# A change to a kernel

A Trainium2 kernel in raw Bass. Each change is traced through the code before it is run; then its result is given, and at the end why.

## The inputs

From the reference program:

~~~python
D_MODEL = 1024
BATCH = 1
SEQ = 1024
DEPTH = 1
DEC_BATCH = 8
DEC_SEQ = 1
PAST_LEN = 1024
PAGE_SIZE = 128
MIX_WIDTH = D_MODEL
HEAD_DIM = 64
CONV_A_WIDTH = MIX_WIDTH // 4
CONV_A_KERNEL = 31
H_DELTA = (3 * MIX_WIDTH) // (8 * HEAD_DIM)
H_FOX = (3 * MIX_WIDTH) // (8 * HEAD_DIM)
DELTA_WIDTH = H_DELTA * HEAD_DIM
FOX_WIDTH = H_FOX * HEAD_DIM
SHORT_CONV = 4
DELTA_CHUNK = 64
Q_BLOCK = 128
FORGET_BIAS_INIT = 2.0
D_FF = ((-(-8 * D_MODEL // 3) + 255) // 256) * 256
SPLITS = [
    CONV_A_WIDTH,
    2 * CONV_A_WIDTH,
    2 * CONV_A_WIDTH + 3 * DELTA_WIDTH,
    2 * CONV_A_WIDTH + 4 * DELTA_WIDTH,
    2 * CONV_A_WIDTH + 4 * DELTA_WIDTH + H_DELTA,
    2 * CONV_A_WIDTH + 4 * DELTA_WIDTH + 2 * H_DELTA,
    2 * CONV_A_WIDTH + 4 * DELTA_WIDTH + 2 * H_DELTA + 3 * FOX_WIDTH,
]
N_IN = SPLITS[-1] + H_FOX
kernel_name = 'hymba_conformer_gdn_fox_step'
~~~

The reference program's inputs, by name, type and shape:

~~~text
x_prompt: float32 [1, 1024, 1024]
x_sample: float32 [8, 1, 1024]
cache_k: float32 [1, 80, 128, 6, 64]
cache_v: float32 [1, 80, 128, 6, 64]
cache_logf: float32 [1, 80, 128, 6]
page_table: int32 [8, 8]
state_conv_a: float32 [1, 8, 30, 256]
state_conv_b: float32 [1, 8, 3, 1152]
state_delta: float32 [1, 8, 6, 64, 64]
w_in: float32 [1, 1024, 3218]
conv_a_w: float32 [1, 31, 256]
conv_a_b: float32 [1, 256]
ln_a_g: float32 [1, 256]
ln_a_b: float32 [1, 256]
conv_b_w: float32 [1, 4, 1152]
a_log: float32 [1, 6]
dt_bias: float32 [1, 6]
norm_b_g: float32 [1, 64]
f_bias: float32 [1, 6]
w_out: float32 [1, 1024, 1024]
g_pre_mix: float32 [1, 1024]
g_post_mix: float32 [1, 1024]
g_pre_ffn: float32 [1, 1024]
g_post_ffn: float32 [1, 1024]
w_gate: float32 [1, 1024, 2816]
w_up: float32 [1, 1024, 2816]
w_down: float32 [1, 2816, 1024]
~~~

## The kernel

This version passes the check below. Parts that the changes do not touch are left out, as marked.

~~~python
from contextlib import ExitStack
import concourse.bass as bass
import numpy as np
from concourse import mybir
F32 = mybir.dt.float32
F32R = mybir.dt.float32r
I32 = mybir.dt.int32
ALU = mybir.AluOpType
ACT = mybir.ActivationFunctionType
AX_X = mybir.AxisListType.X
P = 128
D = 1024
SEQ = 1024
NS = 8
T = SEQ + NS
KD = D // P
# ... lines 17 to 20 left out
HD = 64
H = 6
PAIRS = H // 2
DW = H * HD
# ... lines 25 to 29 left out
NC = SEQ // P
# ... lines 31 to 37 left out
NV = DW + 3 * H
FIRST_TILES = COL_BETA // P
QC_TILES = 2 * DW // P
NPROJ = FIRST_TILES + QC_TILES
T_A, T_GATE, T_QB, T_KB, T_VB, T_Z, T_QC, T_KC = 0, 2, 4, 7, 10, 13, 16, 19
# ... lines 43 to 52 left out
O_VTOK = O_CONST + 16640
O_PROJ = O_VTOK + 9 * NV * 4 + 24
O_H = O_PROJ + NPROJ * T * 4
O_W = O_H + 2 * KD * T * 4
O_END = 229344
COLS = KD * T * 4
# ... lines 59 to 72 left out
def semaphores(nc, ctx, *names):
    got = [nc.alloc_semaphore(n) for n in names]
    ctx.own.extend(got)
    return got
def constants(nc, m):
    off = O_CONST
# ... lines 79 to 114 left out
    at = nc.alloc_sbuf_tensor_at
# ... lines 116 to 121 left out
    off = past + 288
# ... lines 123 to 129 left out
def first_delta_tensors(nc, m):
    tile = [P, 2 * PAIRS, HD]
    size = 2 * PAIRS * HD * 4
    at = nc.alloc_sbuf_tensor_at
# ... lines 134 to 140 left out
    m.d_second_rows = at("d_second_rows", [P, 2, 2 * PAIRS, HD], F32, offset=O_PROJ + T_A * T * 4 + 3 * size)
    m.d_near = O_PROJ + T_A * T * 4 + 5 * size
    assert 5 * size <= (T_GATE - T_A) * T * 4
    m.d_far = O_W + 2 * size
    assert 2 * size <= 4096 and 2 * size <= T * 4
def output_weights(nc, m):
# ... lines 147 to 153 stand in the diff
    assert lo_at[3] + 4096 <= O_FOX
    m.o_hi = at("mo_o_hi", [P, KD, D], F32R, offset=far)
# ... lines 156 to 161 stand in the diff
    eng.dma_start(to, cache[0, bass.ds(page, 1)].rearrange("a t h d -> (a t) (h d)")).then_inc(signal, 16)
def load_pages(eng, m, cache, b, to, signal):
# ... lines 164 to 170 left out
def load_bias(eng, m, h, to, signal):
    line = m.c_dram[h * NC:(h + 1) * NC].rearrange("t p -> (t p)").unsqueeze(0)
    eng.dma_start(to[:], line.to_broadcast([P, SEQ])).then_inc(signal, 16)
class RowNorm:
    def __init__(self, nc, ctx, tag, off):
        at = nc.alloc_sbuf_tensor_at
        self.sums, self.mean, self.root, self.work = [
            at(f"{tag}_{t}", [P, NC + 1], F32, offset=off + n * 64) for n, t in enumerate(("sums", "mean", "root", "work"))]
        self.squared, self.with_eps, self.rooted, self.inverted, self.chain = semaphores(
            nc, ctx, *[f"{tag}_{n}" for n in ("squared", "with_eps", "rooted", "inverted", "chain")])
        self.steps = 0
    def square(self, act, src, junk, c, n):
        act.activation(junk, src, ACT.Square, accum_out=self.sums[0:n, c:c + 1]).then_inc(self.squared, 1)
# ... lines 184 to 207 left out
    def factor(self, c, n):
        return self.root[0:n, c:c + 1]
# ... lines 210 to 228 left out
        at = nc.alloc_sbuf_tensor_at
# ... lines 230 to 233 left out
def load_norm_rows(nc, m, h_hi, h_lo):
    with Phase(nc) as ctx:
        at = nc.alloc_sbuf_tensor_at
        tiles = NC + 1
        rows_of = lambda c: P if c < NC else NS
        tokens = lambda c: slice(c * P, c * P + rows_of(c))
        off = O_PROJ
# ... lines 241 to 254 left out
        ps = ctx.enter_context(nc.psum_tensor("ps_rows", [P, 4, 512], F32))
        (ident_in, g_in, const_in, params_in, gate_cols_in, w_hi_cut, w_lo_cut, scaled, turned, hi_done, lo_done, multiplied, copied,
         cleared, cols_turned, cols_done, warm, next_cut) = semaphores(
# ... lines 258 to 260 left out
        x_in = semaphores(nc, ctx, *[f"x_in{n}" for n in range(4)])
        w_in = semaphores(nc, ctx, *[f"wv_in{k}" for k in range(KD)])
        w = m.w_in[0].rearrange("(k p) n -> p k n", p=P)
        with nc.Block() as block:
            @block.sync
            def _(sp):
# ... lines 267 to 272 left out
                sp.dma_start(g_rows[:], m.g_pre_mix[0:1, :].to_broadcast([P, D])).then_inc(g_in, 16)
                sp.dma_start(m.ident[:], m.tables[0]).then_inc(ident_in, 16)
                sp.dma_start(raw[:, :, DW + H:NV], w[:, :, COL_BETA:COL_QC]).then_inc(gate_cols_in, 16)
                for k in range(KD):
                    sp.dma_start(raw[:, k, 0:DW + H], w[:, k, COL_VC:N_IN]).then_inc(w_in[k], 16)
# ... lines 278 to 314 left out
            def _(act):
                def square(c):
                    n = rows_of(c)
                    act.wait_ge(x_in[c % 4], 16 * (c // 4 + 1))
                    if c >= 3:
                        act.wait_ge(turned, c - 2)
                    norm.square(act, x[c % 4][0:n], xs[c % 3][0:n], c, n)
                    norm.take_root(act, c, c, n)
# ... lines 323 to 326 left out
                def copy_rows(c):
# ... lines 328 to 331 left out
                    act.copy(m.vtok[0:n, c], ps[0:n, c % 4, 0:NV]).then_inc(copied, 1)
# ... lines 333 to 437 left out
def project_and_convolve(nc, m, h_hi, h_lo, begun):
    with Phase(nc) as ctx:
        at = nc.alloc_sbuf_tensor_at
# ... lines 441 to 502 left out
        main = [ctx.enter_context(nc.psum_tensor(f"pc_main{s}", [P, NG, 512], F32)) for s in range(2)]
        side = [ctx.enter_context(nc.psum_tensor(f"pc_side{s}", [P, 512], F32)) for s in range(2)]
        (w_hi, w_lo, multiplied, act_out, conv_links, b_conv, b_raw, silu_done, squared, u_done, zeroed, a_conv,
         a_samples, b_samples, states_in, sum_rooted, sum_inverted, a_squared, a_eps, a_rooted,
         a_inverted, a_centred, a_scaled, filled, emptied_dve, emptied_act, chain, stored, a_stored, b_stored) = semaphores(
# ... lines 508 to 512 left out
        k_stored = semaphores(nc, ctx, *[f"pc_k_stored{b0}" for b0 in range(2)])
        args, exps, ones, logs, gates_done, later_summed, own_done, k_own_stored, gates_stored, inv_hi, head_cut = semaphores(
            nc, ctx, *["gt_" + n for n in ("args", "exps", "ones", "logs", "done", "later_summed", "own_done", "k_own_stored", "stored", "inv_hi", "head_cut")])
        cum_exps, beta_exp_done = semaphores(nc, ctx, "gt_cum_exps", "gt_beta_exp")
        (first_kept, first_argued, first_decayed, first_scaled, first_q_exp, first_qd, first_lower, first_qk, first_chosen,
         first_t_done) = semaphores(nc, ctx, *["d0_" + n for n in (
# ... lines 519 to 557 left out
        def wait_emptied(eng, n):
            count = len([i for i in range(n + 1) if on_dve(i) == on_dve(n)])
            eng.wait_ge(emptied_dve if on_dve(n) else emptied_act, count)
# ... lines 561 to 565 left out
        with nc.Block() as block:
            @block.sync
            def _(sp):
# ... lines 569 to 574 left out
                sp.dma_start(m.o_v_p[0, 0].rearrange("(c p) h d -> p c (h d)", p=P), m.vtok[:, 0:NC, 0:DW]).then_inc(
                    stored, 16)
                sp.dma_start(m.o_v_s[0, :, 0].rearrange("b h d -> b (h d)"), m.vtok[0:NS, NC, 0:DW]).then_inc(
# ... lines 578 to 638 left out
            def _(pe):
                def fill(n):
# ... lines 641 to 728 left out
                    elif kind == "c_sum":
# ... lines 730 to 732 left out
                        for t0 in range(1, NC):
                            last = pe.matmul(c_of(t0), m.ones[:], logf[:, 0:NC - t0], start=False, stop=(t0 == NC - 1),
                                             skip_group_check=True)
# ... lines 736 to 780 left out
            def _(act):
# ... lines 782 to 824 left out
                def conv_rows(g):
                    bank = empty("b_rows", g)
                    act.copy(b_rows[:, g * DW:(g + 1) * DW], bank[0:KB - 1 + NS, 0:DW]).then_inc(emptied_act, 1)
# ... lines 828 to 922 left out
            def _(dve):
# ... lines 924 to 950 left out
                def conv(s):
                    j = s - CONV[0]
                    ps, tile = main[s % 2], m.proj[:, T_QB + j]
# ... lines 954 to 959 left out
                    dve.tensor_copy(raw_b[:, j], ps[:, 2, SEQ - KB + 1 - 2 * TG:TG]).then_inc(b_raw, 1)
# ... lines 961 to 1137 left out
def delta_rule(nc, m):
    with Phase(nc) as ctx:
        at = nc.alloc_sbuf_tensor_at
# ... lines 1141 to 1168 left out
        ps = ctx.enter_context(nc.psum_tensor("dl_ps", [P, 8, 512], F32))
        heads = lambda b: ps[:, b, 0:W].rearrange("p (n t) -> p n t", n=2 * PAIRS)
        stage = (4, 5)
        update, out = 6, 7
# ... lines 1173 to 1180 left out
        (state_zero, keep_ready, qd_ready, diff_added, gram_done, rows_done, uw_done, ws_done, s_done,
         o_done, q_spread, q_exp_done, decay_done, u_copied, w_copied, o_copied, q_copied,
         beta_decayed, lt_done, qk_done, ke_done, kd_done, vb_done, v_new_done, s_added, keys_used,
         first_masked, tt_init, q_zeroed, q_high, q_low) = semaphores(nc, ctx, *["dl_" + n for n in names])
        slot_names = ("x_done", "tt_done", "x_copied", "t_added", "t_turned")
        x_done, tt_done, x_copied, t_added, t_turned = [
            semaphores(nc, ctx, *[f"dl_{n}{s}" for s in range(2)]) for n in slot_names]
        keys_in = semaphores(nc, ctx, *[f"dl_keys_in{p}" for p in range(3)])
        scored = semaphores(nc, ctx, *[f"dl_scored{p}" for p in range(3)])
# ... lines 1190 to 1195 left out
        with nc.Block() as block:
# ... lines 1197 to 1218 left out
            def _(act):
# ... lines 1220 to 1223 left out
                def copy_query(c):
# ... lines 1225 to 1227 left out
                    act.copy(q_rows[:], ps[:, 2 * (c % 2) + 1, 0:DW]).then_inc(q_copied, 1)
# ... lines 1229 to 1246 left out
                def copy_out(c):
                    act.wait_ge(o_done, 2 * c + 2)
                    act.copy(m.yT[:, 2:2 + PAIRS, c * P:(c + 1) * P].rearrange("p i (b t) -> p i b t", b=2),
                             ps[:, out, 0:W].rearrange("p (b i t) -> p i b t", b=2, i=PAIRS)).then_inc(o_copied, 1)
# ... lines 1251 to 1340 left out
            def _(dve):
# ... lines 1342 to 1378 left out
                def new_state(c, b):
                    n = 2 * c + b
                    dve.wait_ge(s_done, n + 1)
# ... lines 1382 to 1416 left out
                def decay_keys(c):
                    dve.wait_ge(rows_done, c + 1)
                    if c >= 2:
                        dve.wait_ge(s_done, 2 * (c - 2) + 2)
# ... lines 1421 to 1463 left out
            def _(pe):
# ... lines 1465 to 1529 left out
                def from_state(c, b):
# ... lines 1531 to 1543 left out
                    for i in range(PAIRS):
                        for e in range(2):
                            pe.matmul(heads(out)[half(e), b * PAIRS + i], m.state[half(e), i],
                                      qd[c % 4][half(e), b * PAIRS + i], start=(i == 0), stop=False,
                                      skip_group_check=True)
                def from_values(c, b):
# ... lines 1550 to 1554 left out
                    last.then_inc(s_done, 1)
                    for i in range(PAIRS):
                        for e in range(2):
                            last = pe.matmul(heads(out)[half(e), b * PAIRS + i], v_new[half(e), i],
                                             qk[c % 4][half(e), b * PAIRS + i], start=False, stop=True,
                                             skip_group_check=True)
# ... lines 1561 to 1600 left out
def attend(nc, m):
    with Phase(nc) as ctx:
        at = nc.alloc_sbuf_tensor_at
        off = O_H + KD * T * 4
        N = NS * H
        QUAD = NS // 2
        PARTS = (range(0, 3), range(3, 6), range(6, NPAGE))
        PIECES = [(s, r) for s in range(2) for r in range(len(PARTS))]
        ROOM = QUAD * len(PARTS[0])
# ... lines 1610 to 1621 left out
        U = len(units)
# ... lines 1623 to 1629 left out
        off = shared
# ... lines 1631 to 1638 left out
        off = O_TAIL_KV + 2 * SEQ * 4
# ... lines 1640 to 1643 left out
        assert off <= O_FOX - 2560, off
        off = O_FOX - 2560
        hl = [put(f"hl{s}", [P, 512], F32R) for s in range(2)]
        sq_last = put("sq_last", [P, PAIRS, P])
        assert off <= O_FOX + 2 * NS * NPAGE * H * 4, off
# ... lines 1649 to 1654 stand in the diff
        ps = ctx.enter_context(nc.psum_tensor("at_ps", [P, 8, 512], F32))
        scores_of = lambda e: ps[:, 2 * e:2 * e + 2].rearrange("p b n -> p (b n)")
        bank_of = lambda n: ps[:, (4, 5, 7)[n % 3]]
        out = ps[:, 6, 0:P]
        half = lambda e: slice(e * HD, (e + 1) * HD)
        flat = lambda t: t.rearrange("p b g h -> p (b g h)")
        last_chunk = slice(T - P, T)
        wide = lambda g: slice(g * 512, (g + 1) * 512)
        (s_done, masked, maxed, exp_done, filled, emptied_dve, emptied_act, pv_done, y_done, p_padded, sample_mixed,
         qkv_copied, inv_done) = semaphores(
             nc, ctx, *["at_" + n for n in (
                 "s_done", "masked", "maxed", "exp_done", "filled", "emptied_dve", "emptied_act", "pv_done", "y_done",
                 "p_padded", "sample_mixed", "qkv_copied", "inv_done")])
        (states_in, ab_ready, keys_ready, logf_added, peaked, diag_done, shifted, p_done, den_summed, dx_used, decayed,
         stored, squared, small_ready, rooted, inverted, hl_zeroed, hi_done, chain, topped, den_chain, gated) = semaphores(
             nc, ctx, *["as_" + n for n in (
                 "states_in", "ab_ready", "keys_ready", "logf_added", "peaked", "diag_done", "shifted", "p_done",
# ... lines 1672 to 1677 stand in the diff
        plan[0] = [("square", 0), ("peak",)]
        plan[1] = [("square", 1), ("top",), ("sums", 0)]
        plan[2] = [("square", 2), ("sums", 1)]
        plan[3] = [("sums", 2), ("den_sum",), ("values", 0, 0)]
        plan[4] = [("dx", 0), ("recip", 0, 1)]
        plan[5] = [("den",), ("dx", 1), ("tot", 0, 1)]
        plan[6] = [("dx", 2), ("fin", 0, 1)]
# ... lines 1685 to 1712 left out
        for u, (j, i) in enumerate(units):
            blocks = 2 * (i + 1)
# ... lines 1715 to 1733 left out
        def wait_filled(eng, what):
            eng.wait_ge(filled, place[what] + 1)
        def wait_emptied(eng, what):
            n = place[what]
            eng.wait_ge(emptied_act if by_act[n] else emptied_dve, sum(a == by_act[n] for a in by_act[:n + 1]))
        with nc.Block() as block:
            @block.sync
            def _(sp):
# ... lines 1742 to 1759 left out
                wait_filled(sp, ("values", 0, 0))
# ... lines 1761 to 1768 left out
                for e in range(2):
                    load_bias(sp, m, 4 + e, third_bias[e], bias_in[2])
# ... lines 1771 to 1779 stand in the diff
                    j, i = units[u]
                    if i == NC - 1:
# ... lines 1782 to 1787 left out
                def beside(what):
# ... lines 1789 to 1796 left out
                    elif what[0] == "norm":
# ... lines 1798 to 1800 left out
                        pool.tensor_tensor(part, part, m.proj[:, T_Z + i, wide(g)], ALU.mult).then_inc(gated, 1)
                    elif what[0] == "norm_last":
                        wait_emptied(pool, what)
                        part = m.yT[:, 2:2 + PAIRS, SEQ:T]
                        pool.tensor_tensor(part, part, m.proj[:, T_Z:T_Z + PAIRS, SEQ:T], ALU.mult).then_inc(gated, 1)
# ... lines 1806 to 1822 left out
            def _(pe):
                def scores(u):
# ... lines 1825 to 1828 left out
                    for b in range(0, n, 512):
                        w = min(512, n - b)
                        for e in range(2):
                            mm = pe.matmul(scores_of(e)[:, b:b + w], m.proj[half(e), T_QC + j, i * P:(i + 1) * P],
                                           m.proj[half(e), T_KC + j, b:b + w], start=True, stop=True)
                            if b + w == n:
                                mm.then_inc(s_done, 1)
                def fill(n):
# ... lines 1837 to 1840 left out
                    if kind == "turn":
                        u, b0, b1 = what[1:]
                        blocks = units[u][1] + 1
                        pe.wait_ge(exp_done, 2 * u + (b1 - 1) // blocks + 1)
# ... lines 1845 to 1924 left out
                    elif kind == "values":
# ... lines 1926 to 1931 left out
                        for k, g in enumerate(PARTS[r]):
                            for c in range(QUAD):
                                p0 = ((QUAD * s + c) * NPAGE + g) * H
                                last = pe.matmul(bank[c * 32:(c + 1) * 32, 0:DW], m.fs_p_wide[:, p0:p0 + 32],
                                                 sample_values[n % 2][:, c, k], start=(k == 0), stop=(k == len(PARTS[r]) - 1),
                                                 skip_group_check=True)
                    else:
                        wait_emptied(pe, ("values", what[1], len(PARTS) - 1))
# ... lines 1940 to 1942 left out
                def values(u):
# ... lines 1944 to 1948 left out
                    for b in range(i + 1):
                        for e in range(2):
                            last = pe.matmul(out[half(e)], m.vtok[:, b, j * P + e * HD:j * P + (e + 1) * HD],
# ... lines 1952 to 1957 stand in the diff
                for u in range(U):
                    if u + 1 < U:
                        scores(u + 1)
                    for n in of_step[u]:
# ... lines 1962 to 1970 stand in the diff
                if u == 0:
                    eng.wait_ge(qkv_copied, 1)
# ... lines 1973 to 1976 left out
            def _(act):
# ... lines 1978 to 2019 left out
                def beside(what):
# ... lines 2021 to 2024 left out
                    elif what[0] == "square":
                        act.wait_ge(qkv_copied, 1)
                        act.activation(sq[:, what[1]], m.yT[:, 2 + what[1], 0:SEQ], ACT.Square).then_inc(squared, 1)
                    elif what == ("o", 1):
                        wait_emptied(act, what)
                        act.wait_ge(p_done, 2)
                        act.activation(sq_last[:], m.yT[:, 2:2 + PAIRS, last_chunk], ACT.Square).then_inc(squared, 1)
# ... lines 2032 to 2034 left out
                act.copy(qkv[:], m.proj[:, T_QB:T_QB + 3 * PAIRS, SEQ:T]).then_inc(qkv_copied, 1)
# ... lines 2036 to 2041 left out
                for u in range(U):
                    mine = [n for n in of_step[u] if by_act[n] or items[n][0] in HL]
                    ahead = mine[:1], mine[1:2], mine[2:]
                    for k in range(3):
# ... lines 2046 to 2050 left out
                        if k < 2 and u + 1 < U:
                            exponents(u + 1, k)
                    for what in plan[u]:
                        beside(what)
                    if u == U - 4:
# ... lines 2056 to 2061 stand in the diff
                den_step = Chain(dve, den_chain)
                def shift(u, e):
                    j, i = units[u]
                    dve.wait_ge(s_done, 2 * u + e + 1)
# ... lines 2066 to 2071 left out
                def finish(u):
                    j, i = units[u]
                    dve.wait_ge(pv_done, u + 1)
                    dve.tensor_copy(m.yT[:, 5 + j, i * P:(i + 1) * P], out).then_inc(y_done, 1)
                def mix_samples():
                    mixed = Chain(dve, sample_mixed)
# ... lines 2078 to 2087 left out
                def empty(n):
# ... lines 2089 to 2112 left out
                    elif kind == "values":
                        wait_emptied(dve, ("values", what[1], what[2] - 1))
                        dve.tensor_tensor(rows[:], rows[:], bank[:, 0:DW], ALU.add).then_inc(emptied_dve, 1)
# ... lines 2116 to 2174 left out
                for u in range(U):
                    mine = [n for n in of_step[u] if not by_act[n]]
                    ahead = [], mine[:1], mine[1:]
                    for k in range(3):
                        for n in ahead[k]:
                            empty(n)
                        if k < 2 and u + 1 < U:
# ... lines 2182 to 2184 left out
                    if u >= 1:
                        finish(u - 1)
# ... lines 2187 to 2194 stand in the diff
def mix_and_feed(nc, m):
    with Phase(nc) as ctx:
        at = nc.alloc_sbuf_tensor_at
        tiles = NC + 1
        chunk_at = (NC,) + tuple(range(NC))
        rows_of = lambda c: P if c < NC else NS
        tokens = lambda c: slice(c * P, c * P + rows_of(c))
        rows_at = lambda p: rows_of(chunk_at[p])
        tokens_at = lambda p: tokens(chunk_at[p])
# ... lines 2204 to 2207 left out
        KH = KD // 2
        BLOCK = KH * TH * 4
        STAT = KH * P * 4
        near, next_to, mid, far = O_PROJ, O_PROJ + COLS, O_PROJ + 2 * COLS, O_H + COLS
        x = [at(f"mo_x{s}", [P, D], F32, offset=O_VTOK + s * 4096) for s in range(2)]
        mix_g = at("mo_mix_g", [P, D], F32, offset=O_VTOK + 8192)
        post = RowNorm(nc, ctx, "mo_post", O_VTOK + 12288)
# ... lines 2215 to 2223 stand in the diff
        low, high = slice(0, KH), slice(KH, KD)
        first, second = slice(0, TH), slice(TH, T)
        own_hi = at("h2_own_hi", [P, KD, TH], F32R, offset=next_to)
        own_lo = at("h2_own_lo", [P, KD, TH], F32R, offset=next_to + 2 * BLOCK)
        t1_hi, t3_hi, t4_hi, b22_hi, t2_hi, t2_lo = [
            at(f"h2_{n}", [P, KH, TH], F32R, offset=far + k * BLOCK)
            for k, n in enumerate(("t1_hi", "t3_hi", "t4_hi", "b22_hi", "t2_hi", "t2_lo"))]
# ... lines 2231 to 2234 left out
        raw = [at(f"ff_raw{s}", [P, 2, KD, P], F32, offset=o) for s, o in enumerate((O_CONST + 512, near + 8 * STAT))]
        w_hi = [at(f"ff_w_hi{s}", [P, KH, P], F32R, offset=near + 2 * s * STAT) for s in range(4)]
        w_lo = [at(f"ff_w_lo{s}", [P, KH, P], F32R, offset=near + (2 * s + 1) * STAT) for s in range(4)]
# ... lines 2238 to 2243 stand in the diff
        sums = [at(f"ff_sum{n}", [P, KH, P], F32, offset=mid + n * STAT) for n in range(4)]
        rest = [at(f"ff_rest{n}", quarter, F32, offset=mid + 8192 + n * 2080) for n in range(3)]
        early_sum = at("ff_early_sum", [P, KH, P], F32, offset=mid + 8192 + 2 * 2080)
        hid_at = (far + 6 * BLOCK, mid + 16384)
        hid = [at(f"ff_hid{s}", [P, 2, 2, 2, TQ], F32, offset=hid_at[s]) for s in range(2)]
        assert far + 6 * BLOCK + 8256 <= O_END and mid + 16384 + 8256 <= O_H and 512 + 8192 <= 9472
# ... lines 2250 to 2264 left out
        blocks = [[at(f"ff_a{n}_{k}", [P, KH * P], F32, offset=o) for k, o in enumerate(offsets)]
# ... lines 2266 to 2271 left out
        p_raw = [at(f"ff_p_raw{s}", [P, 260], F32, offset=o + 2048) for s, o in enumerate(p_at)]
        p_lo = [at(f"ff_p_lo{s}", [P, 260], F32R, offset=o + 2048) for s, o in enumerate(p_at)]
        acc = at("ff_acc", [P, KD, T], F32, offset=O_H)
        x1_at = [near + (10 + 2 * n) * 2048 for n in range(3)] + [mid + n * 4096 for n in range(4)] + [
            far + 6 * BLOCK + n * 4096 for n in range(2)]
        x1 = [at(f"ff_x1_{c}", [P, D], F32, offset=x1_at[c]) for c in range(tiles)]
        scaled_rows = [at(f"ff_scaled{s}", [P, D], F32, offset=a21_at[2 * s]) for s in range(4)]
        junk = [at(f"ff_junk{s}", [P, D], F32, offset=o) for s, o in enumerate((a21_at[8], O_VTOK))]
        ff_g = at("ff_g", [P, D], F32, offset=O_VTOK + 4096)
        ps = ctx.enter_context(nc.psum_tensor("mf_ps", [P, 8, 512], F32))
        bank = lambda b: ps[:, b]
# ... lines 2283 to 2288 stand in the diff
        tasks = [(0, 1), (1, 1), (0, 2), (1, 2), (0, 6), (0, 7), (0, 5), (1, 7), (0, 4), (0, 3), (1, 6), (1, 5), (1, 4),
                 (1, 3)] + [(u, n) for u in range(2, NF) for n in (1, 6, 2, 7, 5, 4, 3)]
        place = {task: q for q, task in enumerate(tasks)}
# ... lines 2292 to 2332 left out
        (mix_g_in, ff_g_in, y_hi_cut, y_lo_cut, mixed, scaled, x1_done, h_done, turned, h2_done,
         own_hi_cut, own_lo_cut, t13_done, tail_done, t2_done, t4_done, moving_hi, moving_lo, b22_lo_cut) = semaphores(
# ... lines 2335 to 2338 left out
        x_in = semaphores(nc, ctx, *[f"mo_x_in{s}" for s in range(2)])
        x1_stored = semaphores(nc, ctx, *[f"mo_x1_stored{s}" for s in range(2)])
        early_summed = nc.alloc_semaphore("ff_early_summed")
        (sum_ready, w_hi_cut, w_lo_cut, multiplied, s1_done, u2_done, u3_done, c11_gated, c11_hidden, c22_done, c21_done,
         c12_done, gated, hidden, step_hi, step_lo, down_done, added, end_turned, end_scaled, sums_set, summed_pool,
         summed_dve, stored, t_summed, t_stored, s3_done, s2_done, s1_sum_done, s4_done, last_hi_cut, last_lo_cut, copied,
         u3_summed, c22_summed) = semaphores(
# ... lines 2346 to 2351 left out
        w_in = semaphores(nc, ctx, "ff_w_in0", "ff_w_in1")
        hid_stored = semaphores(nc, ctx, "ff_hid_stored0", "ff_hid_stored1")
        step_in = semaphores(nc, ctx, *[f"ff_step_in{s}" for s in range(4)])
        block_in = semaphores(nc, ctx, *[f"ff_block_in{s}" for s in range(8)])
        pass_in = semaphores(nc, ctx, *[f"ff_pass_in{s}" for s in range(8)])
        x1_in = semaphores(nc, ctx, *[f"ff_x1_in{c}" for c in range(tiles)])
# ... lines 2358 to 2376 left out
        with nc.Block() as block:
            @block.sync
            def _(sp):
# ... lines 2380 to 2404 left out
                def load_step(j):
# ... lines 2406 to 2413 left out
                    if j >= WIDE:
                        q = (j - WIDE) % 8
                        sp.dma_start(p_raw[q][:, 0:width_of(j)], m.ops_dram[OPERAND[6], k, :, columns_of(j)]).then_inc(
# ... lines 2417 to 2423 stand in the diff
                load_x(1)
                load_w(0)
                load_w(1)
                for p in range(tiles):
                    sp.wait_ge(x1_done, p + 1)
                    sp.dma_start(m.x1_dram[tokens_at(p)], x[p % 2][0:rows_at(p)]).then_inc(x1_stored[p % 2], 16)
# ... lines 2430 to 2451 left out
                for j in range(2, STEPS):
# ... lines 2453 to 2459 left out
                    elif j == 45:
                        sp.dma_start(ff_g[:], m.g_post_ffn[0:1, :].to_broadcast([P, D])).then_inc(ff_g_in, 16)
# ... lines 2462 to 2480 left out
            def _(pool):
# ... lines 2482 to 2521 left out
                pool.wait_ge(mixed, tiles)
# ... lines 2523 to 2528 left out
                for u in range(NF):
# ... lines 2530 to 2532 left out
                    if u % 2 == 1:
                        i = u // 2
                        for n, (done, f, a) in enumerate(((c22_done, 1, 1), (c21_done, 1, 0), (c12_done, 0, 1))):
                            pool.wait_ge(done, u + 1)
                            pool.wait_ge(gated, 3 * i + n + 1)
# ... lines 2538 to 2547 left out
            def _(act):
                def cut_y(p):
# ... lines 2550 to 2556 stand in the diff
                    act.wait_ge(h2_done, p + 1)
                    act.copy(own_hi[:, :, cols], h2[:, :, cols]).then_inc(own_hi_cut, 1)
# ... lines 2559 to 2580 left out
                def gate_rest(u, n):
# ... lines 2582 to 2584 left out
                    act.activation(part, part, ACT.Silu).then_inc(gated, 1)
# ... lines 2586 to 2608 left out
                def square(t):
                    n = rows_of(end_order[t])
                    act.wait_ge(end_turned, t + 1)
                    if t >= 2:
                        act.wait_ge(end.squared, t - 1)
                    if t == LAST_TWO[1]:
                        act.wait_ge(end_scaled, t)
                    end.square(act, ps[0:n, end_banks(t)], halves(junk[t % 2][0:n]), end_order[t], n)
# ... lines 2617 to 2633 stand in the diff
                    act.wait_ge(x1_done, p + 1)
                    pre.square(act, x[p % 2][0:n], buf[p % 2][0:n], p, n)
# ... lines 2636 to 2639 left out
                    act.mul(buf[p % 2][0:n], x[p % 2][0:n], pre.factor(p, n)).then_inc(h_done, 1)
# ... lines 2641 to 2646 left out
                act.wait_ge(mixed, tiles)
# ... lines 2648 to 2700 left out
                square(8)
                c0, count, seen = batches[4]
                act.wait_ge(end.squared, seen)
                act.activation(end.root[:, c0:c0 + count], end.sums[:, c0:c0 + count], ACT.Sqrt, bias=end_eps[:],
                               scale=1.0 / D).then_inc(end.rooted, 1)
            @block.vector
# ... lines 2707 to 2715 stand in the diff
                    dve.tensor_tensor(h2[:, :, tokens_at(p)], columns(turn_banks(p))[:, :, 0:n],
                                      g2.unsqueeze(2).broadcast_to([P, KD, n]), ALU.mult).then_inc(h2_done, 1)
                def cut_own(p):
                    c = chunk_at[p]
                    cols = slice(c * P, min((c + 1) * P, TH))
# ... lines 2721 to 2810 left out
                def subtract_out(j, n):
# ... lines 2812 to 2814 left out
                    dve.tensor_tensor(part, part, ps[:, n, 0:width_of(j)], ALU.subtract).then_inc(added, 1)
# ... lines 2816 to 2853 left out
                def stats(batch):
# ... lines 2855 to 2857 left out
                    dve.wait_ge(end.inverted, batch + 1)
                    for t in range(seen - count, seen):
# ... lines 2860 to 2884 stand in the diff
                    if 2 <= p <= 6:
                        cut_own(p - 1)
# ... lines 2887 to 2889 left out
                dve.wait_ge(mixed, tiles)
# ... lines 2891 to 2970 left out
                sum_rows(LAST_TWO[0], slice(0, D))
                for part in range(2):
                    sum_rows(LAST_TWO[1], slice(part * 512, (part + 1) * 512))
            @block.tensor
# ... lines 2975 to 2987 stand in the diff
                                part = slice(s * 512, (s + 1) * 512)
                                last = pe.matmul(into[:, part], a, b[:, part], start=(step == 0 and i == 0),
                                                 stop=(step == KD - 1 and i == 2))
                    last.then_inc(mixed, 1)
                def turn(p):
                    n = rows_at(p)
# ... lines 2994 to 3041 left out
                def product(q):
# ... lines 3043 to 3047 left out
                    if u == 0 and n in (6, 7, 5, 4):
                        for g in range(2):
                            pe.wait_ge(moving_lo, 2 * (6, 7, 5, 4).index(n) + g + 1)
                            for k in range(KH):
                                for i, (a, b) in enumerate(((w_hi, hi), (w_hi, lo), (w_lo, hi))):
                                    last = pe.matmul(into[:, g], a[q % 4][:, k], b[:, k, g * TQ:(g + 1) * TQ],
                                                     start=(fresh and k == 0 and i == 0), stop=(k == KH - 1 and i == 2),
                                                     skip_group_check=True)
                        last.then_inc(multiplied, 1)
                        return
                    for k in range(KH):
                        for i, (a, b) in enumerate(((w_hi, hi), (w_hi, lo), (w_lo, hi))):
                            for g in range(2):
                                last = pe.matmul(into[:, g], a[q % 4][:, k], b[:, k, g * TQ:(g + 1) * TQ],
                                                 start=(fresh and k == 0 and i == 0), stop=(k == KH - 1 and i == 2),
                                                 skip_group_check=True)
# ... lines 3064 to 3089 left out
                def pass_step(j):
# ... lines 3091 to 3093 left out
                    for n in range(KH):
                        if k == 0:
                            wait_out(j, n)
                        for r, (w, h) in enumerate(((last_hi, p_hi), (last_hi, p_lo), (last_lo, p_hi))):
                            last = pe.matmul(ps[:, n, 0:width], w[k][:, n * P:(n + 1) * P], h[q][:, 0:width],
                                             start=(k == 0 and r == 0), stop=(k == pairs - 1 and r == 2),
                                             skip_group_check=True)
                        last.then_inc(down_done, 1)
                def end_turn(t):
# ... lines 3103 to 3111 left out
                    for k in range(KD):
                        last = pe.transpose(ps[0:n, end_banks(t)].rearrange("p b n -> p (b n)")[:, k * P:(k + 1) * P],
# ... lines 3114 to 3121 stand in the diff
                turn(tiles - 1)
                product(3)
# ... lines 3124 to 3142 left out
def program(nc, m):
    at = nc.alloc_sbuf_tensor_at
# ... lines 3145 to 3159 left out
    h_hi = at("h_hi", [P, KD, T], F32R, offset=O_H)
    h_lo = at("h_lo", [P, KD, T], F32R, offset=O_H + COLS)
    begun = load_norm_rows(nc, m, h_hi, h_lo)
    m.proj = at("proj", [P, NPROJ, T], F32, offset=O_PROJ)
    m.yT = at("yT", [P, KD, T], F32, offset=O_H)
    project_and_convolve(nc, m, h_hi, h_lo, begun)
    delta_rule(nc, m)
    attend(nc, m)
    mix_and_feed(nc, m)
def tables():
    i = np.arange(P)
    row, col = i[:, None], i[None, :]
    t = np.zeros((14, P, P), np.float32)
    t[0] = row == col
# ... lines 3174 to 3230 left out
~~~

## The check

Each version is built for the chip and then run in the instruction-level simulator with its race detector on. The run must end, and the outputs must be finite and agree with the reference within bounds. A version can fail by a data race, a semaphore race, a deadlock, NaN or inf, wrong values, a read of memory that it has not written, or a refusal by the build. The simulator fills memory that was never written with NaN and refuses most reads of bytes that still belong to an earlier tile. The race detector takes semaphore waits and drains, with what follows from them, as order. Queue order serves between TensorE's matmuls and transposes, except in the row-tile case below; on another engine it does not order a compute instruction's write after an earlier compute instruction's read, whatever the distance. It also counts as data races, when nothing orders them, two engines on one PSUM bank and 32-partition quadrant, reads included; two matmuls from different row tiles of one tiling mode into one bank and quadrant; and two Pool instructions in which different Q7 cores both read or both write the same 16 partitions, the cores being counted from each operand's start partition. A wait on an engine's compute instruction covers its earlier compute instructions. Most reads of SBUF or PSUM bytes last written under another tensor's name are refused, padding included.

## Change 1, to the kernel above

~~~diff
--- before.py
+++ after.py
@@ -147,7 +147,8 @@
     at = nc.alloc_sbuf_tensor_at
     far = O_H + COLS
     mid = O_PROJ + 2 * COLS
-    m.o_first = (1, 2, 3, 0, 4, 5, 6, 7)
+    m.o_first = (1, 2, 3, 6, 0, 4, 5, 7)
+    m.o_early = m.o_first[0:4]
     in_first = 6
     lo_at = [far + KD * D * 4 + k * 4096 if k < in_first else mid + 16384 + (k - in_first) * 4096 for k in range(KD)]
     assert lo_at[in_first - 1] + 4096 <= O_END and lo_at[KD - 1] + 4096 <= O_H
@@ -156,6 +157,8 @@
     m.o_raw = [at(f"mo_o_raw{k}", [P, D], F32, offset=lo_at[k]) for k in range(KD)]
     m.o_lo = [at(f"mo_o_lo{k}", [P, D], F32R, offset=lo_at[k]) for k in range(KD)]
     m.o_in = [nc.alloc_semaphore(f"mo_o_in{k}") for k in range(KD)]
+    m.y_hi = [at(f"mo_y_hi{s}", [P, KD, P], F32R, offset=mid + s * 4096) for s in range(2)]
+    m.y_lo = at("mo_y_lo", [P, KD, T], F32R, offset=O_H)
     m.o_hi_cut, m.o_lo_cut = nc.alloc_semaphore("mo_o_hi_cut"), nc.alloc_semaphore("mo_o_lo_cut")
 def load_page(eng, m, cache, b, g, to, signal):
     page = eng.value_load(m.pages[0:1, b * NPAGE + g:b * NPAGE + g + 1], min_val=0, max_val=NPHYS - 1)
@@ -1649,6 +1652,12 @@
         assert 2 * ROOM * DW * 4 == 3 * KV_BYTES
         sample_values = [at(f"at_values{n}", [P, QUAD, len(PARTS[0]), DW], F32, offset=O_PROJ + n * ROOM * DW * 4)
                          for n in range(2)]
+        out_late = [k for k in range(KD) if k not in m.o_early]
+        out_raw = {k: m.o_raw[k] for k in m.o_early}
+        out_raw.update({k: at(f"at_out_raw{k}", [P, D], F32, offset=O_PROJ + n * 4096) for n, k in enumerate(out_late)})
+        assert len(out_late) * 4096 <= ROOM * DW * 4
+        OUT_ORDER = (1, 0, 2, 4, 3, 5, 6, 7)
+        QUARTER = D // 4
         sq = at("at_sq", [P, PAIRS, SEQ], F32, offset=O_PROJ + 2 * KV_BYTES)
         pt = [at(f"at_pt{s}", [P, 2 * NC, P], F32, offset=O_PROJ + 3 * KV_BYTES + s * 2 * NC * P * 4) for s in range(2)]
         assert 3 * KV_BYTES + 4 * NC * P * 4 <= T_Z * T * 4
@@ -1672,6 +1681,9 @@
                  "den_summed", "dx_used", "decayed", "stored", "squared", "small_ready", "rooted", "inverted", "hl_zeroed",
                  "hi_done", "chain", "topped", "den_chain", "gated")])
         values_in = semaphores(nc, ctx, *[f"as_values_in{s}" for s in range(2)])
+        out_in = semaphores(nc, ctx, *[f"at_out_in{k}" for k in out_late])
+        out_landed = {**{k: m.o_in[k] for k in m.o_early}, **dict(zip(out_late, out_in))}
+        out_done, first_y_hi = semaphores(nc, ctx, "at_out_done", "at_first_y_hi")
         bias_in = [m.first_bias_in] + semaphores(nc, ctx, "at_bias_in1", "at_bias_in2")
         opening = [("v",), ("ab",)]
         plan = {u: [] for u in range(U)}
@@ -1771,9 +1783,12 @@
                 for n in range(3, len(PIECES)):
                     wait_filled(sp, ("values",) + PIECES[n - 2])
                     load_values(n)
+                wait_filled(sp, ("values", 1, 1))
+                sp.wait_ge(s_done, 4 * NC)
+                for k in (1, 0, 2, 4, 6, 5, 7):
+                    sp.dma_start(out_raw[k][:], m.w_out[0, k * P:(k + 1) * P]).then_inc(out_landed[k], 16)
                 wait_filled(sp, ("norm_last",))
-                for k in m.o_first[0:3]:
-                    sp.dma_start(m.o_raw[k][:], m.w_out[0, k * P:(k + 1) * P]).then_inc(m.o_in[k], 16)
+                sp.dma_start(out_raw[3][:], m.w_out[0, 3 * P:4 * P]).then_inc(out_landed[3], 16)
             @block.gpsimd
             def _(pool):
                 def masks(u):
@@ -1952,6 +1967,18 @@
                                              pt[u % 2][:, e * (i + 1) + b], start=(b == 0), stop=(b == i),
                                              skip_group_check=True)
                     last.then_inc(pv_done, 1)
+                def sample_out(blocks):
+                    for k in blocks:
+                        if k in (2, 3, 4):
+                            pe.wait_ge(gated, 2 * PAIRS + 1)
+                        elif k >= 5:
+                            pe.wait_ge(sample_mixed, 6)
+                        pe.wait_ge(out_landed[k], 16)
+                        for g in range(4):
+                            last = pe.matmul(ps[g * 32:g * 32 + NS, 3, 0:QUARTER], m.yT[:, k, SEQ:T],
+                                             out_raw[k][:, g * QUARTER:(g + 1) * QUARTER], start=(k == OUT_ORDER[0]),
+                                             stop=(k == OUT_ORDER[-1]), skip_group_check=True)
+                        last.then_inc(out_done, 1)
                 scores(0)
                 for n in range(len(opening)):
                     fill(n)
@@ -1962,9 +1989,12 @@
                         fill(n)
                     if u >= 1:
                         values(u - 1)
+                    if U - 4 <= u < U - 1:
+                        sample_out(((1, 0), (2, 4), (3,))[u - U + 4])
                 values(U - 1)
                 for n in last_items:
                     fill(n)
+                sample_out(OUT_ORDER[5:])
             def turned(eng, copy, n):
                 u, b0, b1 = items[n][1:]
                 wait_filled(eng, items[n])
@@ -2056,6 +2086,10 @@
                         k = m.o_first[0]
                         act.wait_ge(m.o_in[k], 16)
                         act.copy(m.o_hi[:, k], m.o_raw[k][:]).then_inc(m.o_hi_cut, 1)
+                    if u == U - 3:
+                        act.wait_ge(gated, PAIRS)
+                        wait_emptied(act, ("fin", 1, 0))
+                        act.copy(m.y_hi[1][:, 0:KD - 1], m.yT[:, 0:KD - 1, 0:P]).then_inc(first_y_hi, 1)
             @block.vector
             def _(dve):
                 step = Chain(dve, chain)
@@ -2187,8 +2221,13 @@
                     if u == U - 3:
                         k = m.o_first[0]
                         dve.wait_ge(m.o_hi_cut, 1)
+                        dve.wait_ge(out_done, 1)
                         dve.tensor_tensor(m.o_lo[k][:], m.o_raw[k][:], m.o_hi[:, k].bitcast(F32), ALU.subtract).then_inc(
                             m.o_lo_cut, 1)
+                    if u == U - 2:
+                        dve.wait_ge(first_y_hi, 1)
+                        dve.tensor_tensor(m.y_lo[:, 0:KD - 1, 0:P], m.yT[:, 0:KD - 1, 0:P],
+                                          m.y_hi[1][:, 0:KD - 1].bitcast(F32), ALU.subtract)
                 finish(U - 1)
                 for n in last_items:
                     empty(n)
@@ -2215,9 +2254,8 @@
         pre = RowNorm(nc, ctx, "mo_pre", O_VTOK + 12288 + 256)
         end = RowNorm(nc, ctx, "ff_end", O_VTOK + 12288 + 512)
         end_eps = at("ff_end_eps", [P, 1], F32, offset=O_VTOK + 12288 + 768)
-        y_hi = [at(f"mo_y_hi{s}", [P, KD, P], F32R, offset=mid + s * 4096) for s in range(2)]
+        y_hi, y_lo = m.y_hi, m.y_lo
         buf = [at(f"mo_buf{s}", [P, D], F32, offset=mid + 8192 + s * 4096) for s in range(2)]
-        y_lo = at("mo_y_lo", [P, KD, T], F32R, offset=O_H)
         h2 = at("h2", [P, KD, T], F32, offset=O_H)
         h2_lo = at("h2_lo", [P, KD, T], F32R, offset=O_H)
         o_hi, o_raw, o_lo, o_in, o_hi_cut, o_lo_cut = m.o_hi, m.o_raw, m.o_lo, m.o_in, m.o_hi_cut, m.o_lo_cut
@@ -2238,6 +2276,7 @@
         off = near + 8 * STAT + 8192
         quarter = [P, 2, TQ]
         s1 = [at(f"ff_s1_{s}", quarter, F32, offset=off + s * 2080) for s in range(2)]
+        sample_rows = at("mo_sample_rows", [NS, D], F32, offset=off)
         u2 = at("ff_u2", quarter, F32, offset=off + 2 * 2080)
         u3 = at("ff_u3", quarter, F32, offset=off + 3 * 2080)
         assert off + 4 * 2080 <= next_to
@@ -2283,6 +2322,7 @@
         rows_banks = lambda p: slice(2, 4) if p % 2 == 0 else slice(0, 2)
         turn_banks = lambda p: slice(6, 8) if p % 2 == 0 and p < tiles - 1 else slice(4, 6)
         wide = lambda b, n: ps[0:n, b].rearrange("p b n -> p (b n)")
+        rows_out = lambda p: sample_rows[:] if p == 0 else wide(rows_banks(p), rows_at(p))
         halves = lambda t: t.rearrange("p (a n) -> p a n", a=2)
         columns = lambda b: ps[:, b].rearrange("p b (k t) -> p (b k) t", k=4)
         end_banks = lambda t: slice(4 + 2 * (t % 2), 6 + 2 * (t % 2))
@@ -2417,7 +2457,7 @@
                             pass_in[q], 16)
                         return
                     sp.dma_start(m_raw[s][:], m.ops_dram[OPERAND[j // pairs], k]).then_inc(step_in[s], 16)
-                for k in m.o_first[3:]:
+                for k in m.o_first[4:]:
                     sp.dma_start(o_raw[k][:], m.w_out[0, k * P:(k + 1) * P]).then_inc(o_in[k], 16)
                 sp.dma_start(mix_g[:], m.g_post_mix[0:1, :].to_broadcast([P, D])).then_inc(mix_g_in, 16)
                 load_x(0)
@@ -2550,7 +2590,8 @@
                     n = rows_at(p)
                     if p >= 2:
                         act.wait_ge(mixed, p - 1)
-                    act.copy(y_hi[p % 2][:, :, 0:n], m.yT[:, :, tokens_at(p)]).then_inc(y_hi_cut, 1)
+                    blocks = slice(KD - 1, KD) if p == 1 else slice(0, KD)
+                    act.copy(y_hi[p % 2][:, blocks, 0:n], m.yT[:, blocks, tokens_at(p)]).then_inc(y_hi_cut, 1)
                 def cut_own(p):
                     c = chunk_at[p]
                     cols = slice(c * P, min((c + 1) * P, TH))
@@ -2617,17 +2658,21 @@
                 def take_root(batch):
                     c0, count, _ = batches[batch]
                     end.take_root(act, batch, c0, P, count)
-                cut_y(0)
+                cut_y(1)
                 for k in m.o_first[1:]:
                     act.wait_ge(o_in[k], 16)
                     act.copy(o_hi[:, k], o_raw[k][:]).then_inc(o_hi_cut, 1)
-                cut_y(1)
+                    if k == m.o_early[-1]:
+                        for g in range(4):
+                            last = act.copy(sample_rows[:, g * 256:(g + 1) * 256], ps[g * 32:g * 32 + NS, 3, 0:256])
+                        last.then_inc(mixed, 1)
+                cut_y(2)
                 for p in range(tiles):
                     n = rows_at(p)
                     act.wait_ge(mixed, p + 1)
-                    post.square(act, wide(rows_banks(p), n), buf[p % 2][0:n], p, n)
+                    post.square(act, rows_out(p), buf[p % 2][0:n], p, n)
                     post.take_root(act, p, p, n)
-                    if p + 2 < tiles:
+                    if 3 <= p + 2 < tiles:
                         cut_y(p + 2)
                     if p == tiles - 1:
                         keep_first(0)
@@ -2707,9 +2752,10 @@
             def _(dve):
                 def cut_y(p):
                     n = rows_at(p)
-                    dve.wait_ge(y_hi_cut, p + 1)
-                    dve.tensor_tensor(y_lo[:, :, tokens_at(p)], m.yT[:, :, tokens_at(p)], y_hi[p % 2][:, :, 0:n].bitcast(F32),
-                                      ALU.subtract).then_inc(y_lo_cut, 1)
+                    blocks = slice(KD - 1, KD) if p == 1 else slice(0, KD)
+                    dve.wait_ge(y_hi_cut, p)
+                    dve.tensor_tensor(y_lo[:, blocks, tokens_at(p)], m.yT[:, blocks, tokens_at(p)],
+                                      y_hi[p % 2][:, blocks, 0:n].bitcast(F32), ALU.subtract).then_inc(y_lo_cut, 1)
                 def turn(p):
                     n = rows_at(p)
                     dve.wait_ge(turned, p + 1)
@@ -2860,25 +2906,25 @@
                         scale(t)
                 dve.memset(end.sums[:], 1.0).then_inc(sums_set, 1)
                 dve.memset(end_eps[:], RMS_EPS).then_inc(sums_set, 1)
-                cut_y(0)
+                cut_y(1)
                 for n, k in enumerate(m.o_first[1:], 1):
                     dve.wait_ge(o_hi_cut, n + 1)
                     dve.tensor_tensor(o_lo[k][:], o_raw[k][:], o_hi[:, k].bitcast(F32), ALU.subtract).then_inc(o_lo_cut, 1)
-                cut_y(1)
+                cut_y(2)
                 dve.wait_ge(mix_g_in, 16)
                 for p in range(tiles):
                     n = rows_at(p)
                     post.take_mean(dve, p, n)
                     post.invert(dve, p, p, n)
                     dve.wait_ge(post.inverted, p + 1)
-                    dve.scalar_tensor_tensor(out=buf[p % 2][0:n], in0=wide(rows_banks(p), n), scalar=post.factor(p, n),
+                    dve.scalar_tensor_tensor(out=buf[p % 2][0:n], in0=rows_out(p), scalar=post.factor(p, n),
                                              in1=mix_g[0:n], op0=ALU.mult, op1=ALU.mult).then_inc(scaled, 1)
                     dve.wait_ge(scaled, p + 1)
                     dve.wait_ge(x_in[p % 2], 16 * (p // 2 + 1))
                     dve.tensor_tensor(x[p % 2][0:n], x[p % 2][0:n], buf[p % 2][0:n], ALU.add).then_inc(x1_done, 1)
                     if p >= 1:
                         turn(p - 1)
-                    if p + 2 < tiles:
+                    if 3 <= p + 2 < tiles:
                         cut_y(p + 2)
                     pre.take_mean(dve, p, n)
                     pre.invert(dve, p, p, n)
@@ -2975,13 +3021,17 @@
             def _(pe):
                 def mix(p):
                     n = rows_at(p)
-                    pe.wait_ge(y_lo_cut, p + 1)
+                    if p >= 2:
+                        pe.wait_ge(y_lo_cut, p)
                     if p >= 2:
                         pe.wait_ge(scaled, p - 1)
                     into = wide(rows_banks(p), n)
                     for step, k in enumerate(m.o_first):
-                        if p == 0:
+                        if p == 1:
                             pe.wait_ge(o_lo_cut, step + 1)
+                        if p == 1 and step == KD - 1:
+                            pe.wait_ge(y_lo_cut, 1)
+                            pe.wait_ge(mixed, 1)
                         hi, lo = y_hi[p % 2][:, k, 0:n], y_lo[:, k, tokens_at(p)]
                         for i, (a, b) in enumerate(((hi, o_hi[:, k]), (hi, o_lo[k][:]), (lo, o_hi[:, k]))):
                             for s in range(2):
@@ -3114,8 +3164,8 @@
                                             acc[:, k, tokens(c)], m.ident[:])
                     last.then_inc(end_turned, 1)
                 for p in range(tiles):
-                    mix(p)
                     if p >= 1:
+                        mix(p)
                         turn(p - 1)
                 for q in range(3):
                     product(q)
~~~

### Trace

1. Hunks in order.
 - `o_first` becomes (1,2,3,6,0,4,5,7), and `o_early` is its first four.
 - `y_hi`, `y_lo` move into `m`.
 - attend gains `out_late` = 0,4,5,7, `at_out_raw*` at O_PROJ, `OUT_ORDER`, and semaphores `at_out_in*`, `at_out_done`, `at_first_y_hi`.
 - sync loads all eight w_out blocks.
 - PE gains `sample_out` into bank 3. Act gains a cut of chunk 0, and DVE gains its low part plus a wait on `out_done`.
 - mix_and_feed gains `mo_sample_rows` and `rows_out`. It loads only `o_first[4:]`, shifts the cut order and counts, has Act copy bank 3 and raise `mixed`, and drops `mix(0)`.

2. Space and loads. Blocks 0,4,5,7 take 16384 bytes against ROOM*DW*4 = 12*384*4 = 18432, over `at_values0`. Pieces are numbered 0..5 and piece 4, (1,1), is the last in buffer 0. `wait_filled(sp, ("values", 1, 1))` covers that reader. Closed.

3. Does block 6 land on live bytes? COLS = 33024, so mid+16384 = O_PROJ+82432. Its 4096 bytes cover the last 128 bytes of tile 19 and most of tile 20, the keys of j=0 and j=1. `scores` raises s_done by 2 per unit, so `s_done >= 4*NC` = 32 means 16 units, all of j=0 and j=1 if units run j by j. The unit list is left out. Block 3 still waits for `norm_last`; the buffers beneath blocks 1 and 2 are on left-out lines.

4. Bank 3. `scores_of(1)` is banks 2:4, and bank 3 is used when n > 512. `sample_out` runs at u=20,21,22 and after the end. If the last four units have i=3,2,1,0, then n = 512 down to 128 and bank 3 is idle. The unit order is left out, but leaving block 7 out of the early chunk-0 cut fits i=0 coming last. The printed fills use banks 4,5,7 and the values use 6, so no printed line collides.

5. Accumulation. At u=20 come blocks 1,0; at u=21, 2,4; at u=22, 3; at the end, 5,6,7. Start is true only on block 1 and stop only on block 7. Output g is at partitions 32g..32g+7, columns 0:256. By the Trainium skill's PSUM page the first matmul clears bits per bank and quadrant, so four starts in four quadrants do not clear one another. Operands are fp32 on both sides, with K=128 and M=8. Legal.

6. Could the extra waits deadlock? Block 3 needs the load after `norm_last`. The old code put block 1 behind the same event and Act waited for it at U-4=20, before block 3 is needed at u=22. DVE at u=21 waits for `out_done >= 1`, raised at PE step 20 by block 1. DVE at u=22 waits for `first_y_hi`, which Act raises at u=21 after gated 3 and ("fin",1,0). The plan placing the latter is left out. No printed line forms a cycle.

7. y_hi[1]: mid+4096 = O_PROJ+70144, ending at 74240, inside query tiles 16 and 17, j=0 and 1. DVE writes `y_lo[:, 0:7, 0:128]` over yT in place. Do later readers want the yT name there? `sample_out` reads only SEQ:T, and `finish(23)`, if i=0, writes block 7. In the next phase `cut_y(1)` takes block 7 only. Moving both names into `m` keeps writer and reader under one name. Closed.

8. Counts in mix_and_feed. Act runs cut_y(1), cut_y(2), then 3..8: `y_hi_cut` 1,2,3... DVE waits p, matching. PE waits `y_lo_cut >= p`, and for p=1 `y_lo_cut >= 1` at step 7, block 7. `cut_y(2)` on Act waits `mixed >= 1`, already raised by Act's own four copies. `cut_y(3)` waits 2, raised by mix(1). PE's `wait_ge(mixed, 1)` stands before the inc of mix(1), so the two incrementers are ordered: no semaphore race. With p=8, mixed reaches 9 = tiles.

9. Weights in mix(1): block 1 has o_lo from attend, and the other seven raise `o_lo_cut` to 8. Blocks 2,3,6 carry `m.o_raw` names and `m.o_in` 16 from attend; 0,4,5,7 are reloaded under `o_raw`. OK.

10. `mo_sample_rows` is at near+24576, right behind ff_raw1, which ends at near+16384+8192. Act writes 8 partitions by four copies before square reads them as [8,1024]; `mixed >= 1` orders Act's copies, and DVE gets it through the post chain. Right name, fully written.

11. Who writes the bytes those copies read? In mix_and_feed `ps = ctx.enter_context(nc.psum_tensor("mf_ps", ...))`, and Act reads `ps[g * 32:g * 32 + NS, 3, 0:256]`. Does any mf_ps writer touch bank 3 first? `rows_banks(1)` = 0:2, so mix(1) writes banks 0 and 1. Turns use 4:8. mix(2), on 2:4, comes later and waits for `scaled >= 1`, behind this copy. mix(0), which formerly filled banks 2:4, is gone.

12. The last writer of bank 3 is therefore `sample_out` in attend, through `ps` there, which is `psum_tensor("at_ps", ...)`. That is another tensor, entered in attend's Phase context and released with it. Unlike y_hi, y_lo and o_raw, it was not moved into `m`. On the chip the PSUM data would persist, as the skill's PSUM page says of data and bits. The check, however, refuses most reads of bytes last written under another tensor's name.

13. Weighing. Races and deadlock found no printed support; the bank-3 use in attend leans on left-out unit order. The name mismatch is met on every schedule, at Act's first copy into sample_rows. The forecast is a refused read of bank 3 under `mf_ps` while it holds `at_ps` data.

Verdict before the run: it reads memory that it has not written, or goes out of bounds (chance of passing: 22 in 100).

### Result

The version read memory that it had not written, or went out of bounds.

~~~text
RuntimeError: Attempt to read data for psum tensor mf_ps (id: 10) accessed memory that's potentially conflicting with
  - at_ps (line 1664, 
~~~

## Trying a fix

Steps 11 and 12 found this fault. The message names `mf_ps` as the tensor read and `at_ps` (line 1664) as the conflicting owner; its remainder is cut. Bank 3 must be emptied under the `at_ps` name inside `attend`, into an SBUF name held in `m`, leaving `mixed` counting unchanged.

~~~diff
--- before.py
+++ after.py
@@ -160,4 +160,5 @@
     m.y_hi = [at(f"mo_y_hi{s}", [P, KD, P], F32R, offset=mid + s * 4096) for s in range(2)]
     m.y_lo = at("mo_y_lo", [P, KD, T], F32R, offset=O_H)
+    m.sample_held = at("mo_sample_held", [NS, D], F32, offset=O_PROJ + 28672)
     m.o_hi_cut, m.o_lo_cut = nc.alloc_semaphore("mo_o_hi_cut"), nc.alloc_semaphore("mo_o_lo_cut")
 def load_page(eng, m, cache, b, g, to, signal):
@@ -2091,4 +2092,9 @@
                         wait_emptied(act, ("fin", 1, 0))
                         act.copy(m.y_hi[1][:, 0:KD - 1], m.yT[:, 0:KD - 1, 0:P]).then_inc(first_y_hi, 1)
+                act.wait_ge(out_done, KD)
+                for g in range(4):
+                    last = act.copy(m.sample_held[:, g * QUARTER:(g + 1) * QUARTER], ps[g * 32:g * 32 + NS, 3, 0:QUARTER])
+                last.then_inc(first_y_hi, 1)
+                act.wait_ge(first_y_hi, 2)
             @block.vector
             def _(dve):
@@ -2664,7 +2670,5 @@
                     act.copy(o_hi[:, k], o_raw[k][:]).then_inc(o_hi_cut, 1)
                     if k == m.o_early[-1]:
-                        for g in range(4):
-                            last = act.copy(sample_rows[:, g * 256:(g + 1) * 256], ps[g * 32:g * 32 + NS, 3, 0:256])
-                        last.then_inc(mixed, 1)
+                        act.copy(sample_rows[:], m.sample_held[:]).then_inc(mixed, 1)
                 cut_y(2)
                 for p in range(tiles):
~~~

Bank 3 is now read only as `at_ps`, after all eight `out_done` increments, and `mixed` keeps its counts. The held rows fill O_PROJ+28672 to O_PROJ+32768, over `at_sq` and `at_values1`, whose PE reads precede the eighth increment, and just behind `mo_sample_rows`. `u2` and `u3` reuse them later. The risks are a left-out tensor on those bytes and a race or wrong value that the refusal hid; a pass is more likely than not. Chance of passing: 75 in 100.

The patched version passed the check.

The run confirms that bank 3, read under its own name at the end of `attend` and handed over in `m.sample_held`, is accepted; nothing was run on a chip. The patch cures the fault. It keeps the early product of `sample_out` and adds one SBUF copy. Only the sums that `sample_out` left in bank 3 are now read solely as `at_ps`; `mix_and_feed` still reads the bank as `mf_ps` once `mix(2)` has written it. The closing `act.wait_ge(first_y_hi, 2)` was not tested alone. That the held bytes are free rests partly on left-out lines.

## Why change 1 failed

The rule that decides the case comes from the check: most reads of bytes last written under another tensor's name are refused, even where the addresses agree. Before the change `mix(0)` filled banks 2 and 3 through the later phase's own tensor, so the reads of `rows_banks(0)` found that name. The Trainium skill's PSUM page says that data persists until overwritten, so on a chip the four copies would likely find the sums; only the checker objects.

The trace in hindsight. Steps 11 and 12 decided it, and both hold. Step 3's placing of block 6 holds too: a tile is 4128 bytes and tile 19, counted from 0, ends at O_PROJ+82560, so the block covers the last 128 bytes of tile 19 (j=0) and 3968 bytes of tile 20 (j=1), whose sample columns are the last 32 bytes, outside the block. The sample columns of tile 19 lie inside the block. The safety of block 6 still rests on the units running j by j and on any reader of those sample columns being done, which the printed lines do not show. The pass of the patched version, with the same load, settles it for the simulator. Steps 4 and 6 also leaned on left-out unit order or plan.

To carry over. When a change makes one phase read a result that an earlier phase left behind, in PSUM or in SBUF, check that the reader uses the writer's tensor name: allocate one tensor across both phases, or copy the result to a shared tensor before the first phase ends, as was done here.
